# A change to a kernel

A Trainium2 kernel in Tile for eight cores. Each change is traced through the code before it is run; then its result is given, and at the end why.

## The inputs

From the reference program:

~~~python
D_MODEL = 1024
BATCH = 1
SEQ = 512
DEPTH = 2
N_HEADS = 16
HEAD_DIM = D_MODEL // N_HEADS
N_KV_HEADS = 4
GROUP = N_HEADS // N_KV_HEADS
ROT_DIM = HEAD_DIM // 4
ROPE_THETA = 500000.0
WINDOW = 128
BLOCK = 128
CONV_WIDTH = D_MODEL
CONV_K = 3
D_FF = -(-8 * D_MODEL // (3 * 256)) * 256
Q_W = N_HEADS * HEAD_DIM
KV_W = N_KV_HEADS * HEAD_DIM
IN_COLS = Q_W + 2 * KV_W + 3 * CONV_WIDTH + 2 * D_MODEL
RMS_EPS = 1e-6
NEG_INF = -1e30
kernel_name = "hybrid_gated_swa_shortconv_encoder"
_drawn_inputs = setup_float32
def setup_float32(seed: int = 0) -> dict:
    key = jax.random.key(0)
    ks = jax.random.split(key, 16)
    f32 = jnp.float32
    def nrm(k, shape, fan_in):
        return jax.random.normal(k, shape, f32) * (fan_in ** -0.5)
    def gain(k):
        return 1.0 + 0.05 * jax.random.normal(k, (DEPTH, D_MODEL), f32)
    return {
        "x": jax.random.normal(ks[0], (BATCH, SEQ, D_MODEL), f32),
        "g_pre_mix": gain(ks[1]),
        "w_in": nrm(ks[2], (DEPTH, D_MODEL, IN_COLS), D_MODEL),
        "attn_sink": 0.5 * jax.random.normal(ks[3], (DEPTH, N_HEADS), f32),
        "conv_w": nrm(ks[4], (DEPTH, CONV_K, CONV_WIDTH), CONV_K),
        "w_attn_proj": nrm(ks[5], (DEPTH, Q_W, D_MODEL), Q_W),
        "w_conv_proj": nrm(ks[6], (DEPTH, CONV_WIDTH, D_MODEL), CONV_WIDTH),
        "w_out": nrm(ks[7], (DEPTH, D_MODEL, D_MODEL), D_MODEL),
        "g_post_mix": gain(ks[8]),
        "g_pre_ffn": gain(ks[9]),
        "w_gate": nrm(ks[10], (DEPTH, D_MODEL, D_FF), D_MODEL),
        "w_up": nrm(ks[11], (DEPTH, D_MODEL, D_FF), D_MODEL),
        "w_down": nrm(ks[12], (DEPTH, D_FF, D_MODEL), D_FF),
        "g_post_ffn": gain(ks[13]),
    }
def setup_float32(seed=0):
    import zlib
    import numpy as np
    out = dict(_drawn_inputs(seed))
    spreads = {}
    factors = {'attn_sink': 8.0}
    for name, (base, spread) in spreads.items():
        noise = np.random.default_rng([zlib.crc32(name.encode()), seed]).standard_normal(out[name].shape)
        drawn = base * np.exp(spread * noise) if base else spread * noise
        out[name] = __import__('jax').numpy.asarray(drawn.astype(out[name].dtype))
    for name, factor in factors.items():
        out[name] = (out[name] * factor).astype(out[name].dtype)
    return out
def setup_inputs():
    return {k: jnp.asarray(v).astype(jnp.bfloat16) for k, v in setup_float32(0).items()}
~~~

## The kernel

This version passes the check below. Parts that the changes do not touch are left out, as marked.

~~~python
import re
import numpy as np
import ml_dtypes
from concourse import bass, mybir
_CORES = ("core_a", "core_b", "hbm")
AF = mybir.ActivationFunctionType
OP = mybir.AluOpType
BF = mybir.dt.bfloat16
F32 = mybir.dt.float32
I32 = mybir.dt.int32
G8 = [list(range(8))]
D = 1024
SEQ = 512
CH = 2
CW = SEQ // CH
NB = CW // 128
EPS = 1e-6
FK = 22
NF = 352
def input_shard_spec():
    c = _CORES
    return {
        "g_post_mix": (None, c),
        "g_pre_ffn": (None, c),
        "g_post_ffn": (None, c),
        "attn_sink": (None, c),
        "conv_w": (None, None, c),
        "w_attn_proj": (None, None, c),
        "w_conv_proj": (None, None, c),
        "w_out": (None, None, c),
        "w_gate": (None, None, c),
        "w_up": (None, None, c),
        "w_down": (None, None, c),
    }
def _consts():
    ident = np.eye(128, dtype=np.float32)
    i = np.arange(128)
    mask_prev = np.where(i[None, :] >= i[:, None], 0.0, -1e30)
    mask_next = np.where(i[None, :] <= i[:, None], 0.0, -1e30)
    swap = np.zeros((128, 128), np.float32)
    for h in range(2):
        for j in range(8):
            a, b = h * 64 + j, h * 64 + j + 8
            swap[a, b] = swap[b, a] = 1.0
    id2 = np.concatenate([np.eye(64), np.eye(64)], axis=1)
    sw2 = np.concatenate([swap[:64, :64], swap[:64, :64]], axis=1)
    dup = np.concatenate([np.concatenate([id2, sw2], axis=1), np.zeros((64, 256))], axis=0)
    return np.concatenate([ident, mask_prev, mask_next, swap, dup], axis=1).astype(ml_dtypes.bfloat16)
def _rope():
    pos = np.arange(SEQ, dtype=np.float32)
    ang = np.stack([pos * np.float32(500000.0 ** (-(2.0 * j) / 16.0)) for j in range(8)])
    cos = np.concatenate([np.cos(ang), np.cos(ang)])
# ... lines 53 to 174 stand in the diff
    ENGINES = ("PE", "DVE", "ACT", "POOL", "SP")
    TICK = 3.4133
# ... lines 177 to 182 stand in the diff
        self.slots = slots
        self.filler = None
    def add(self, name, eng, dur, deps, emit, alloc=None, uses=(), dma=None, follows=()):
        assert name not in self.at, name
        self.at[name] = len(self.ops)
        m = re.match(r"(?:send[a-z]+)?([01i])([01])(.*)", name)
        lead = bool(m) and (m.group(2) == "0" or m.group(3) in self.SHARED)
        choice = dur if isinstance(dur, dict) else {eng: dur}
        self.ops.append(
            dict(
                name=name,
                choice=choice,
                two=isinstance(dur, dict),
                deps=list(deps),
                emit=emit,
                alloc=[] if alloc is None else (alloc if isinstance(alloc, list) else [alloc]),
                uses=list(uses),
                dma=dma,
                follows=list(follows),
                lead=lead,
            )
        )
    def prepare(self):
        ops = self.ops
        n = len(ops)
        self.pred = pred = [[self.at[d] for d in o["deps"]] for o in ops]
        self.maker = maker = {k: i for i, o in enumerate(ops) for _, k in o["alloc"]}
        self.users = {k: 0 for k in maker}
        for i, o in enumerate(ops):
            for k in o["uses"]:
                self.users[k] += 1
                if maker[k] not in pred[i]:
                    pred[i].append(maker[k])
        self.head = [[self.at[d] for d in o["follows"]] for o in ops]
        self.tail = [[] for _ in ops]
        self.succ = [[] for _ in ops]
        for i in range(n):
            for j in pred[i]:
                self.succ[j].append(i)
            for j in self.head[i]:
                self.tail[j].append(i)
        self.prio = prio = [0.0] * n
        left = [len(s) for s in self.succ]
        todo = [i for i in range(n) if not left[i]]
        while todo:
# ... lines 228 to 233 left out
            prio[i] = d + max([prio[j] for j in self.succ[i]], default=0.0)
# ... lines 235 to 238 left out
    def order(self, nudge=()):
        ops, pred, succ, head, tail, maker = self.ops, self.pred, self.succ, self.head, self.tail, self.maker
        n = len(ops)
        prio = [p + self.bias * o["lead"] for p, o in zip(self.prio, ops)]
        for i, d in nudge:
            prio[i] += d
# ... lines 245 to 247 left out
        held = {c: [[0.0, None] for _ in range(k)] for c, k in self.slots.items()}
# ... lines 249 to 251 left out
        fifo = 0.0
        reader = {}
        cols = {}
        streak = {}
        TICK, PHASE = self.TICK, self.PHASE
        def rate(k):
            if k not in streak:
                if cols.get(k - 1, 0.0) >= 3060:
                    streak[k] = rate_streak(k - 1) + 1
                else:
                    streak[k] = 0
            return (0.000833, 0.000417)[1] if streak[k] == 1 else (0.000833 if streak[k] == 0 else 0.000513)
        def rate_streak(k):
            rate(k)
            return streak[k]
        def matmul(t, c):
            while c > 0:
                k = int((t + PHASE) / TICK)
                r = rate(k)
                room = (k + 1) * TICK - PHASE - t
                m = min(c, room / r + 1e-6)
                cols[k] = cols.get(k, 0.0) + m
                t += m * r
                c -= m
            return t
        out = []
        for _ in range(n):
            best = None
            for i, r in ready.items():
                o = ops[i]
                if o["alloc"]:
                    ts = sorted(
                        s[0] for s in held[o["alloc"][0][0]] if s[1] is None or users[s[1]] == 0
                    )
                    if len(ts) < len(o["alloc"]):
                        continue
                    r = max(r, ts[len(o["alloc"]) - 1])
                for e, d in o["choice"].items():
                    f = free[e]
                    t = r if r > f else f
# ... lines 292 to 301 stand in the diff
                gap = t - free["PE"]
                if self.filler and gap > 0.5:
                    f = min(
                        (s for s in held["pz"] if (s[1] is None or users[s[1]] == 0) and s[0] <= free["PE"] + 0.1),
                        key=lambda s: s[0],
                        default=None,
                    )
                    if f is not None:
                        g = free["PE"] + 0.05
                        while True:
                            k = int((g + PHASE) / TICK)
                            if g + 256 * rate(k) > t - 0.15:
                                break
                            out.append((g, n, "PE"))
                            g = matmul(g, 256)
                        f[0] = max(f[0], g)
                free["PE"] = fin = matmul(t, o["choice"][e])
            else:
                free[e] = fin = t + o["choice"][e]
            begun[i] = fin
            x = fin + self.LAT[e]
            if o["dma"] is not None:
                s = max(fifo, t + {"POOL": 0.37, "SP": 1.2}[e])
                fifo = s + o["dma"]
                x = fifo + {"POOL": 0.33, "SP": 0.9}[e]
            end[i] = x
            for c, k in o["alloc"]:
                s = min((s for s in held[c] if s[1] is None or users[s[1]] == 0), key=lambda s: s[0])
                s[0], s[1] = x, k
            for k in o["uses"]:
                users[k] -= 1
                if e != "PE":
                    reader[k] = (e, x)
                for s in held[ops[maker[k]]["alloc"][0][0]]:
                    if s[1] == k:
                        s[0] = max(s[0], x)
            for j in succ[i] + tail[i]:
                missing[j] -= 1
                if not missing[j]:
                    ready[j] = max([end[p] for p in pred[j]] + [begun[p] for p in head[j]])
# ... lines 342 to 349 left out
def kernel(tc, ins, outs):
# ... lines 351 to 355 left out
    plan = Plan({"pz": 3, "ps": 4, "pm": 1})
    add = plan.add
    T = {}
    with (
# ... lines 360 to 363 left out
        tc.psum_pool(name="pm", bufs=1) as pm,
    ):
# ... lines 366 to 372 left out
        def mt(key):
            t = T[key] = pm.tile([128, CW], F32, name="sm")
# ... lines 375 to 392 left out
        gxf = keep.tile([128, 8], F32, name="gxf")
# ... lines 394 to 396 left out
        gt = keep.tile([128, 9], F32, name="gt")
# ... lines 398 to 400 left out
        sink = keep.tile([128, 4], F32, name="sink")
        nsink = keep.tile([128, 4], F32, name="nsink")
        xR = [keep.tile([128, NB, 128], F32R, name=f"xR{c}") for c in range(CH)]
        fill = keep.tile([128, 256], BF, name="fill")
        taps = keep.tile([128, 2, 3, 128], BF, name="taps")
        win = ins["w_in"]
        kvo = (pid // 2) * 64
        col = {
# ... lines 409 to 411 left out
            "cb": pid * 128 + 1536,
            "cc": pid * 128 + 2560,
            "cx": pid * 128 + 3584,
            "ga": pid * 128 + 4608,
            "gb": pid * 128 + 5632,
        }
        W = [dict(), dict()]
        for l in range(2):
            for n in ("q", "kv", "cc", "cx", "cb", "ga", "gb", "w_conv_proj", "w_attn_proj", "w_out"):
# ... lines 421 to 424 left out
        def pieces(l, n, parts):
# ... lines 426 to 431 left out
            if n in col:
                width = 64 if n in ("k", "v") else 128
                t = W[l]["kv"] if width == 64 else W[l][n]
# ... lines 435 to 456 left out
        def load(l, n, after, parts=1, depth=2):
            for i, (dur, dst, s) in enumerate(pieces(l, n, parts)):
# ... lines 459 to 470 left out
                add(name, "SP", 1.2 if name == "load0k0" else 0.38, prev + list(after), emit, dma=dur, follows=load.queue[-1:])
# ... lines 472 to 493 left out
        uniq = {id(b): b for b in bufs.values()}.values()
        with tc.collective(replica_groups=G8, shared_outs=[b[:] for b in uniq], sems=n_sems) as cc:
            sems = list(cc.sems)
            def send_now(dst, src, pattern):
                s = sems.pop(0)
                inc = cc.remote_dma_broadcast_einops(
                    dst, src, remote_sem=s, repeat=pattern, sizes={"a": 16} if "a b" in pattern else None
                )
                return cc.wait_inc(s, inc, acquire=[dst])
# ... lines 503 to 509 left out
            def pe(name, dur, deps, f, **k):
                add(name, "PE", dur, deps, f, **k)
# ... lines 512 to 531 left out
                        w[:].bitcast(I32),
                        T[k + "ms"][:].bitcast(I32),
                        -0.5,
                        float(0x5F3759DF),
                        op0=OP.mult,
                        op1=OP.add,
                    )
                def hh():
                    h = wk(k + "h", [128, NB], F32, "nh" + k[1:])
                    for b in range(NB):
                        w = T[k + "w"][:, b : b + 1]
                        r = V.scalar_tensor_tensor(
                            h[:, b : b + 1], w, T[k + "ms"][:, b : b + 1], w, op0=OP.mult, op1=OP.mult
                        )
                    return r
                def qq():
                    q = wk(k + "q", [128, NB], F32, "nq" + k[1:])
                    return V.scalar_tensor_tensor(
                        q[:], T[k + "h"][:], -10.0 / 3.0, T[k + "h"][:], op0=OP.add, op1=OP.mult
                    )
                def fin():
                    y = wk(k + "y", [128, NB], F32R, "ny" + k[1:])
                    return V.scalar_tensor_tensor(
                        y[:], T[k + "q"][:], 5.0, T[k + "w"][:], op0=OP.add, op1=OP.mult
                    )
                p = k + "r"
                for s, d, f in (("n1", 0.072, seed), ("n3", 0.26, hh), ("n4", 0.072, qq), ("y", 0.072, fin)):
                    dve(k + s, d, [p], f)
                    p = k + s
            def pre_scale(k, recv, square):
                rsqrt(k, recv)
                def bc():
                    p = mt(k + "pb")
                    for b in range(NB):
                        i = PE.matmul(
                            p[:, b * 128 : (b + 1) * 128],
                            T[k + "y"][:, b : b + 1].broadcast_to([128, 128]),
                            identf[:],
                            start=True,
                            stop=True,
                        )
                    return i
                pe(k + "bc", 385, [k + "y"], bc, alloc=("pm", k + "pb"))
                act(
                    k + "R",
                    0.264,
                    [],
                    lambda: A.activation(wk(k + "R", [128, CW], F32, "R" + k[1:])[:], T[k + "pb"][:], AF.Copy),
                    uses=[k + "pb"],
                )
                if square:
                    act(
                        k + "R2",
                        0.264,
                        [],
                        lambda: A.activation(wk(k + "R2", [128, CW], F32, "RR" + k[1:])[:], T[k + "pb"][:], AF.Square),
                        uses=[k + "pb"],
                    )
            def sums(k, src, scale, depss, n, l, c, uses=()):
                S = T[n, l, c]
                def part(b):
                    def f(e):
                        if e == "ACT":
                            j = wk(f"{k}ja{b}", [128, 128], BF, f"sja{b}")
                            return A.activation(
                                j[:], src()[:, b, :], AF.Square, scale=scale, accum_out=S[:, b, 0:1]
                            )
                        j = wk(f"{k}jd{b}", [128, 128], BF, f"sjd{b}")
                        return V.scalar_tensor_tensor(
                            j[:],
                            src()[:, b, :],
                            scale * scale,
                            src()[:, b, :],
                            op0=OP.mult,
                            op1=OP.mult,
                            accum_out=S[:, b, 0:1],
                        )
                    eng = {"ACT": 0.26} if uses else {"ACT": 0.293, "DVE": 0.263}
                    add(f"{k}s{b}", None, eng, depss[b] + ["sums0"], f, uses=uses)
                for b in range(NB):
                    part(b)
                send(
                    f"send{n}{l}{c}",
                    [k + "s0", k + "s1"],
                    lambda: bufs[n, l, c][:],
# ... lines 617 to 620 left out
            def xpose(k, src, ds, g, n, l, c, idn):
# ... lines 622 to 626 left out
                pe(k + "tr", 385, ds, tr, alloc=("ps", k + "xt"))
                act(
                    k + "xg",
                    0.358,
                    ["gt"],
# ... lines 632 to 635 left out
            def mm(k, bank, half, w, rhs, deps, m=128, parts=2, xd=([], [])):
                step = 8 // parts
                prev = []
                for i in range(parts):
# ... lines 640 to 653 left out
                    name = k if i == parts - 1 else f"{k}_{i}"
                    if i == 0 and half == 0:
                        pe(name, 256 * step, deps + xd[i], f, alloc=("pz", bank))
# ... lines 657 to 659 left out
            def rowmm(k, n_ks, w, rhs, depss):
# ... lines 661 to 663 left out
                for i, (n_k, deps) in enumerate(zip(n_ks, depss)):
# ... lines 665 to 680 left out
                    name = k if k0 == total else f"{k}_{i}"
                    if i == 0:
                        pe(name, 256 * n_k, deps, f, alloc=("pz", k))
# ... lines 684 to 688 left out
            def post(k, l, c, gi, n, nxt, xdep):
# ... lines 690 to 698 left out
                for b in range(NB):
                    def up(b=b):
                        return V.scalar_tensor_tensor(
                            xR[c][:, b, :],
                            T[k + "pg"][:, b, :],
                            T[k + "y"][:, b : b + 1].bitcast(F32),
                            xR[c][:, b, :].bitcast(F32),
# ... lines 706 to 711 left out
                xpose(k2, lambda b: xR[c][:, b, :], [k + "x0", k + "x1"], g, nn, nl, c, identf[:])
                sums(k2, lambda: xR[c][:].bitcast(F32), 8.0 / 3.0 / 32.0, [[k + "x0"], [k + "x1"]], nn + "s", nl, c)
            def final(k, l, c, n_ks, w, rhs, depss):
                S = T["fs", l, c]
                for b in range(NB):
# ... lines 717 to 720 left out
                    for i, (n_k, deps) in enumerate(zip(n_ks, depss)):
# ... lines 722 to 734 left out
                        if i == 0:
                            pe(name, 128 * n_k, deps, f, alloc=("pz", kb + "p"))
# ... lines 737 to 744 left out
                    act(kb + "s", 0.26, ["sums0", kb + "p"], sq, uses=[kb + "p"])
# ... lines 746 to 791 left out
                    dve(kb + "pg", 0.2, ["gpost1", kb + "p", kb + "s"], pg, uses=[kb + "p"])
                    def up(kb=kb, b=b):
                        o = wk(kb + "xo", [128, 128], BF, "xo" + kb[1:])
                        return V.scalar_tensor_tensor(
                            o[:], T[kb + "pg"][:], T[kb + "y"][:], xR[c][:, b, :].bitcast(F32), op0=OP.mult, op1=OP.add
# ... lines 797 to 812 left out
            def gain(n, l):
                i = 8 if n == "pre_mix" else l
                return gt[:, i : i + 1]
# ... lines 816 to 821 left out
            dve("fill0", 0.2, [], ones)
            def act0():
                d = A.dma_start(out=gx[:], in_=ins["g_pre_mix"][0].rearrange("(p k) -> p k", p=128))
                A.activation(wk("act0", [1, 128], BF, "act0")[:], onesb[:], AF.Tanh)
                return d
            act("act0", 2.4, ["fill0"], act0)
# ... lines 828 to 833 left out
            sp("id", 0.1, lambda: SP.dma_start(out=cst[:, 0:128], in_=cdram[:, 0:128]))
            xload(1)
            xload(2)
            dve("init", 0.14, ["id"], lambda: V.tensor_copy(identf[:], ident))
            def sums0():
# ... lines 839 to 843 left out
            dve("sums0", 0.7, [], sums0)
            dve("gxf", 0.08, ["act0"], lambda: V.tensor_copy(gxf[:], gx[:]))
            def g_pe():
                p = mt("pg")
                return PE.matmul(p[:, 0:9], gv[:], ident[0:9, 0:9], start=True, stop=True)
            pe("g_pe", 220, ["gvl0", "gvl1", "gvl2", "id"], g_pe, alloc=("pm", "pg"))
            dve("gt", 0.1, [], lambda: V.tensor_copy(gt[:], T["pg"][:, 0:9]), uses=["pg"])
            def mk_taps():
                for l in range(2):
                    for i in range(3):
                        r = V.tensor_scalar(taps[:, l, i, :], ident, gt[:, 2 + 3 * l + i : 3 + 3 * l + i], None, op0=OP.mult)
                return r
            dve("taps", 1.0, ["gt"], mk_taps)
            for h in range(2):
# ... lines 858 to 866 left out
                pe(f"gp_pe{h}", 470, [f"gpl{h}", "fill0"], gp_pe, alloc=("ps", f"pg{h + 1}"))
# ... lines 868 to 880 left out
            def sk_pe():
                p = mt("psk")
                return PE.matmul(p[:, 0:4], onesb[:], sk1[:], start=True, stop=True)
            pe("sk_pe", 220, ["skl", "fill0"], sk_pe, alloc=("pm", "psk"))
            def sk():
                V.tensor_copy(sink[:], T["psk"][:, 0:4])
                return V.tensor_scalar(nsink[:], T["psk"][:, 0:4], -1.0, None, op0=OP.mult)
            dve("sink", 0.2, [], sk, uses=["psk"])
            def tab0():
                V.memset(tab[:, 0, :], 1.0)
                return V.memset(tab[:, 1, :], 0.0)
            dve("tab0", 0.8, [], tab0)
            load(0, "k", [], 1, 99)
            load(0, "v", [], 1, 99)
            for h in range(2):
                sp(
# ... lines 897 to 901 left out
                    ["tab0"],
# ... lines 903 to 906 left out
            sp("skl", 0.01, lambda: SP.dma_start(
                out=sk1[:], in_=ins["attn_sink"][:, :].flatten().rearrange("(o f) -> o f", o=1)))
            sp("gvl0", 0.01, lambda: SP.dma_start(
                out=gv[2:8, :], in_=ins["conv_w"][:, :, :].rearrange("l k c -> (l k) c")))
            sp("gvl1", 0.01, lambda: SP.dma_start(out=gv[0:2, :], in_=ins["g_pre_ffn"][:, :]))
            sp("gvl2", 0.01, lambda: SP.dma_start(out=gv[8:9, :], in_=ins["g_pre_mix"][1:2, bass.ds(pid * 128, 128)]))
            for c in range(CH):
                for j in range(4):
                    k = f"i{c}t{j}"
                    for b in range(NB):
# ... lines 917 to 929 left out
                        if b == 0:
                            pe(f"{k}_{b}", 256, [x, "id"], tr, alloc=("ps", k))
                        else:
                            pe(f"{k}_{b}", 300, [x, f"{k}_0"], tr, uses=[k])
                    for i in range(2):
                        kk = 2 * j + i
                        def xev(e, kk=kk, i=i, k=k, c=c):
                            s = T[k][:, i * CW : (i + 1) * CW]
                            if e == "ACT":
                                return A.activation(xT[c][:, kk, :], s, AF.Copy, scale=gxf[:, kk : kk + 1])
                            return V.tensor_scalar(xT[c][:, kk, :], s, gxf[:, kk : kk + 1], None, op0=OP.mult)
                        add(f"i{c}e{kk}", None, {"ACT": 0.358, "DVE": 0.39}, ["gxf", f"{k}_1"], xev, uses=[k])
# ... lines 942 to 954 left out
            for n in ("cc", "cx", "cb", "ga", "gb"):
                load(0, n, [], 1, 99 if n in ("cc", "cx") else 4)
# ... lines 957 to 959 left out
            for c in range(CH):
                dve(
                    f"xR{c}",
                    0.2,
                    ["xin"],
                    lambda c=c: V.tensor_copy(xR[c][:], xin[:, c * NB : (c + 1) * NB, :]),
# ... lines 966 to 980 left out
            def layer(l):
                kr, vn, uu = f"{l}kr", f"{l}vn", f"{l}u"
                def shared():
                    wk(kr, [128, SEQ], BF, "kr")
                    wk(vn, [128, 4, 64], BF, "Vn")
                    u = wk(uu, [128, SEQ + 2], BF, "u")
                    V.memset(u[:, 0:1], 0.0)
                    return V.memset(u[:, SEQ + 1 : SEQ + 2], 0.0)
                dve(f"sh{l}", 0.14, ["01osb", "00cw", "01cw"] if l else [], shared)
                for c in range(CH):
                    first_half(l, c, kr, vn, uu)
                for c in range(CH):
                    second_half(l, c)
            def first_half(l, c, kr, vn, uu):
# ... lines 995 to 1000 left out
                for n, bank, half in (
                    ("kv", "b0", 0),
                    ("q", "b0", 1),
                    ("cc", "b1", 0),
                    ("cx", "b1", 1),
                    ("cb", "b2", 0),
                    ("ga", "b3", 0),
                    ("gb", "b3", 1),
                ):
                    w = W[l][n]
                    ld = loaded(l, "k") + loaded(l, "v") if n == "kv" else loaded(l, n)
# ... lines 1012 to 1021 left out
                def R():
                    return T[k + "xR"]
                def qkv():
                    return V.tensor_tensor(
                        wk(k + "qkv", [128, 2, CW], BF, "qkv" + k[1:])[:],
# ... lines 1027 to 1030 left out
                dve(k + "qkv", 0.6, [k + "xR", k + "kv", k + "q"], qkv, uses=[k + "b0"])
                for t, trig in (("rc", cos), ("rs", sin)):
                    dve(
                        k + t,
                        0.335,
                        [k + "qkv"] + (["tab0", "tab1", "tab2"] if l == 0 else []),
                        lambda t=t, trig=trig: V.tensor_tensor(
                            wk(k + t, [128, 2, CW], BF, t + k[1:])[:],
                            T[k + "qkv"][:],
# ... lines 1040 to 1043 left out
                def rot(n, half, m, a, b, dst):
                    def f():
                        p = st(k + n + "p")
                        PE.matmul(p[:, 0:CW], a, T[k + "rc"][0:m, half, :], start=True, stop=False)
                        return PE.matmul(p[:, 0:CW], b, T[k + "rs"][0:m, half, :], start=False, stop=True)
                    pe(k + n + "p", 720 if n == "k" else 512, [k + "rc", k + "rs"] + (["cst"] if l == 0 else []), f, alloc=("ps", k + n + "p"))
# ... lines 1050 to 1054 left out
                rot("k", 0, 64, id2, sw2, lambda: T[kr][:, cs])
                rot("q", 1, 128, ident, swap, lambda: wk(k + "qr", [128, CW], BF, "qr" + k[1:])[:])
                def vt():
                    p = st(k + "vt")
                    for b in range(NB):
                        r = PE.matmul(
                            p[:, b * 64 : (b + 1) * 64],
                            T[k + "qkv"][64:128, 0, b * 128 : (b + 1) * 128],
# ... lines 1063 to 1067 left out
                pe(k + "vt", 128, [k + "qkv"], vt, alloc=("ps", k + "vt"))
                def vnb(e):
                    dst = T[vn][:, c * NB : (c + 1) * NB, :].rearrange("p b d -> p (b d)")
                    if e == "ACT":
                        return A.activation(dst, T[k + "vt"][:, 0:128], AF.Copy)
                    return V.tensor_copy(dst, T[k + "vt"][:, 0:128])
                add(k + "vn", None, {"ACT": 0.16, "DVE": 0.2}, [f"sh{l}"], vnb, uses=[k + "vt"])
# ... lines 1075 to 1082 left out
                ev(
                    "ccr",
                    "cc",
                    [k + "xR2", k + "cx"],
                    lambda: T[k + "xR2"][:],
                    lambda: wk(k + "ccr", [128, CW], BF, "ccr" + k[1:])[:],
                )
                ev(
                    "uu",
                    "cx",
                    [k + "ccr", f"sh{l}"],
                    lambda: T[k + "ccr"][:],
                    lambda: T[uu][:, 1 + c * CW : 1 + (c + 1) * CW],
                )
                ev(
                    "cbr",
                    "cb",
                    [k + "xR"],
                    lambda: R()[:],
                    lambda: wk(k + "cbr", [128, CW], BF, "cbr" + k[1:])[:],
                )
                o = c * CW
                def cw():
                    p = st(k + "cw")
                    for i in range(3):
                        r = PE.matmul(
                            p[:, 0:CW], taps[:, l, i, :], T[uu][:, o + i : o + i + CW], start=(i == 0), stop=(i == 2)
                        )
                    return r
                pe(k + "cw", 768, ["taps", f"{l}0uu", f"{l}1uu"], cw, alloc=("ps", k + "cw"))
                dve(
                    k + "cv",
                    0.335,
                    [k + "cbr"],
                    lambda: V.tensor_tensor(T[k + "cbr"][:], T[k + "cw"][:, 0:CW], T[k + "cbr"][:], op=OP.mult),
                    uses=[k + "cw"],
                )
                send(f"sendv{l}{c}", [k + "cv"], lambda: bufs["v", l, c][:], lambda: T[k + "cbr"][:])
                def gg():
                    t = wk(k + "gg", [128, 2, CW], BF, "gg" + k[1:])
# ... lines 1123 to 1128 left out
                dve(k + "gg", 0.6, [k + "ga", k + "gb", k + "xR"], gg, uses=[k + "b3"])
                act(
                    k + "tg",
                    0.52,
                    [k + "gg"],
                    lambda: A.activation(T[k + "gg"][:], T[k + "gg"][:], AF.Tanh, scale=0.5),
                )
                for b in range(NB):
# ... lines 1137 to 1150 left out
                    def sc(bs=bs, k0=k0, k1=k1, nk=nk, g=g, kb_=kb_):
                        p = [st(f"{kb_}{h}S") for h in range(2)]
                        for h in range(2):
                            hs = slice(h * 64, (h + 1) * 64)
                            r = PE.matmul(
                                p[h][:, 0 : nk * 128],
                                T[k + "qr"][hs, bs],
                                T[kr][hs, k0 * 128 : k1 * 128],
# ... lines 1159 to 1174 left out
                    pe(
                        kb_ + "S",
                        128 * (nk + 2 * (nk - 1)) + 200,
                        [k + "qr"] + [x + "kr" for x in need],
                        sc,
                        alloc=[("ps", f"{kb_}{h}S") for h in range(2)],
# ... lines 1181 to 1204 left out
                    dve(
                        kb_ + "nm",
                        0.08,
                        [f"{kb_}0mx", f"{kb_}1mx", "sink"],
                        lambda kb_=kb_: V.scalar_tensor_tensor(
# ... lines 1210 to 1217 left out
                    dve(
# ... lines 1219 to 1221 left out
                        lambda kb_=kb_: V.tensor_tensor(
                            T[kb_ + "es"][:], T[kb_ + "nm"][:], sink[:, 2 * l : 2 * l + 2], op=OP.add
# ... lines 1224 to 1231 left out
                    dve(
# ... lines 1233 to 1235 left out
                        lambda kb_=kb_: V.tensor_tensor(
# ... lines 1237 to 1245 left out
                    for h in range(2):
# ... lines 1247 to 1260 left out
                        pe(i + "pt", 128 * nk, [i + "dg", i + "P"], ptr, alloc=("ps", i + "pt"))
# ... lines 1262 to 1267 left out
                        def pv(i=i, h=h, bs=bs, k0=k0, nk=nk, first=(b == 0 and h == 0)):
                            if first:
                                st(k + "oT")
                            for j in range(nk):
                                r = PE.matmul(
                                    T[k + "oT"][h * 64 : (h + 1) * 64, bs],
                                    T[vn][:, k0 + j, :],
# ... lines 1275 to 1279 left out
                        d = [i + "PT"] + [x + "vn" for x in need]
                        if b == 0 and h == 0:
                            pe(i + "pv", 128 * nk, d, pv, alloc=("ps", k + "oT"))
                        else:
                            pe(i + "pv", 128 * nk, d + [f"{k}a00pv"], pv, uses=[k + "oT"])
                act(
                    k + "osb",
                    0.264,
                    [f"{k}a{b}{h}pv" for b in range(NB) for h in range(2)],
                    lambda: A.activation(wk(k + "osb", [128, CW], BF, "osb" + k[1:])[:], T[k + "oT"][:, 0:CW], AF.Copy),
                    uses=[k + "oT"],
                )
                send(f"sendo{l}{c}", [k + "osb"], lambda: bufs["o", l, c][:], lambda: T[k + "osb"][:])
            def second_half(l, c):
                k = f"{l}{c}"
                for n, w, m, g in (("zc", "w_conv_proj", "m2", 1), ("za", "w_attn_proj", "m1", 0)):
                    src = bufs["v" if n == "zc" else "o", l, c]
                    mm(
# ... lines 1298 to 1302 left out
                        [f"send{'v' if n == 'zc' else 'o'}{l}{c}"] + loaded(l, w),
                    )
                    dve(
                        k + m,
                        0.335,
                        [k + n, k + "tg"],
                        lambda n=n, m=m, g=g: V.scalar_tensor_tensor(
                            wk(k + m, [128, CW], BF, m + k[1:])[:],
                            T[k + "gg"][:, g, :],
# ... lines 1312 to 1318 left out
                dve(
                    k + "mi",
                    0.2,
                    [k + "m1", k + "m2"],
                    lambda: V.tensor_tensor(
                        T[k + "m1"][:], T[k + "m1"][:], T[k + "m2"][:], op=OP.add
                    ),
                )
                send(f"sendm{l}{c}", [k + "mi"], lambda: bufs["m", l, c][:], lambda: T[k + "m1"][:])
                rowmm(k + "mp", [8], W[l]["w_out"], bufs["m", l, c], [[f"sendm{l}{c}"] + loaded(l, "w_out")])
                xdep = [f"xR{c}"] if l == 0 else []
# ... lines 1330 to 1332 left out
                for j in range(3):
# ... lines 1334 to 1336 left out
                    for half, (n, w) in enumerate((("g", "w_gate"), ("u", "w_up"))):
# ... lines 1338 to 1346 left out
                        dve(
                            kj + n + "r",
                            0.335,
                            [kj + "g", kj + "u", k + "yR"],
                            lambda n=n, kj=kj, m=m: V.tensor_tensor(
                                wk(kj + n + "r", [128, CW], BF, f"f{n}r" + kj[1:])[0:m, :],
                                T[kj + n][0:m, :],
                                T[k + "yR"][0:m, :],
# ... lines 1355 to 1401 left out
                rowmm(k + "fp", [8, 8, 6], W[l]["w_down"], bufs["f", l, c], fd)
                post(k + "f", l, c, 2 + l, "fs", ("x", 1, gain("pre_mix", 1)), [])
            for n in ("k", "v", "q", "cc", "cx", "cb", "ga", "gb"):
# ... lines 1405 to 1411 left out
            def filler():
                if "fill0" not in last:
# ... lines 1414 to 1421 left out
~~~

## The check

Each version is built for the chip and then run in the instruction-level simulator with its race detector on. The run must end, and the outputs must be finite and agree with the reference within bounds. A version can fail by a data race, a semaphore race, a deadlock, NaN or inf, wrong values, a read of memory that it has not written, or a refusal by the build. The simulator fills memory that was never written with NaN and refuses most reads of bytes that still belong to an earlier tile. Tile gives a tile its slot at its first write; tiles of one tag take their slots in the order in which the code first writes them, while other ready work may be reordered; a deadlock over slots is found when the kernel is built.

## Change 1, to the kernel above

~~~diff
--- before.py
+++ after.py
@@ -53,122 +53,27 @@
     sin = np.concatenate([np.sin(ang), -np.sin(ang)])
     return np.concatenate([cos, sin], axis=1).astype(ml_dtypes.bfloat16)
 NUDGE = {
-    "fill0": -20.75, "act0": -10.75, "xrow0": 13, "id": 3.5, "xrow1": 12, "xrow2": 10.5, "init": -1.5,
-    "sums0": -1.25, "gxf": 2.25, "g_pe": 1.75, "gt": 54, "taps": -54, "gp_pe0": -121.25, "gpost0": 9.25,
-    "gp_pe1": -41.75, "gpost1": 22.25, "sk_pe": -6.75, "sink": -4, "tab0": -3, "load0k0": 15.5, "load0v0":
-    9.25, "tab1": -3.5, "tab2": -13.75, "load0q0": 45.5, "xrow3": 17.5, "skl": 5.5, "gvl0": 9.25, "gvl1":
-    9.25, "gvl2": -15, "i0t0_0": -49.5, "i0t0_1": -34.75, "i0e0": 8.75, "i0e1": -94, "i0t1_0": 23.75,
-    "i0t1_1": -0.25, "i0e2": -2.5, "i0e3": -10.25, "i0t2_1": -30.75, "i0e4": -10.25, "i0e5": 0.75, "i0t3_0":
-    1.25, "i0t3_1": 1.5, "i0e6": -7.75, "i0e7": -4.25, "i0s0": 4.5, "i1t0_0": -0.5, "i1t0_1": 4.5, "i1e0":
-    1.75, "i1e1": -39, "i1t1_0": 4.25, "i1t1_1": -0.5, "i1e2": -33, "i1e3": -0.75, "i1t2_0": 18.25, "i1t2_1":
-    49.75, "i1e4": -63.75, "i1e5": -56.75, "i1t3_0": 7, "i1t3_1": 11, "i1e6": -16.75, "i1e7": -2, "i1s0":
-    -33.25, "i1s1": -27, "load0cc0": 32.75, "load0cx0": 25.5, "load0cb0": 0.5, "load0ga0": 7, "load0gb0":
-    -10.25, "xR0": 7.5, "xR1": -1.75, "gpl0": 9, "gpl1": 1.5, "load0w_conv_proj0": 18.5, "load0w_attn_proj0":
-    27.75, "load0w_out0": -12, "load0w_out1": -7.75, "load0w_gate0": 6.5, "load0w_gate1": 6.5, "load0w_gate2":
-    6.5, "load0w_gate3": 23.25, "load0w_up0": 34, "load0w_up1": 7.25, "load0w_up2": 13.25, "load0w_up3": 20.5,
-    "load0w_down0": 52.5, "load0w_down1": 35.5, "load0w_down2": 8.5, "load0w_down3": 46.25, "load0w_down4":
-    14, "load0w_down5": 51.5, "load0w_down6": 6, "load0w_down7": 24.75, "load0w_down8": 8.75, "load0w_down9":
-    -1.25, "load0w_down10": 4.5, "load0w_down11": 5.75, "load0w_down12": 4, "load0w_down13": 32.75,
-    "load0w_down14": -13.5, "load0w_down15": 3, "load1k0": -2, "load1k1": -1.25, "load1v1": -2, "load1q0":
-    15.5, "load1q1": -9.25, "load1q2": 10, "load1q3": 7.75, "load1cc0": -12.25, "load1cc1": 5.75, "load1cc2":
-    -24.25, "load1cc3": 35.25, "load1cx1": -9.25, "load1cx2": -7.75, "load1cx3": -34.5, "load1cb0": -10.75,
-    "load1cb1": -44, "load1cb2": -24.5, "load1ga0": -3.5, "load1ga1": 19.75, "load1ga2": -39.5, "load1ga3":
-    -13, "load1gb0": -4.75, "load1gb1": 0.5, "load1gb2": -9.75, "load1gb3": -30, "load1w_conv_proj0": 10,
-    "load1w_conv_proj1": -10.75, "load1w_attn_proj0": -2.5, "load1w_attn_proj1": -31, "load1w_out0": 4.5,
-    "load1w_out1": 11.75, "load1w_gate0": -2.5, "load1w_gate2": -18.75, "load1w_gate3": -14.25, "load1w_up0":
-    -3.25, "load1w_up2": 3.5, "load1w_down0": -11.25, "load1w_down4": -0.75, "load1w_down5": -14.5,
-    "load1w_down6": 4.25, "load1w_down7": -12.5, "load1w_down8": 18.75, "load1w_down9": -13, "load1w_down10":
-    -43, "load1w_down11": -14.5, "load1w_down12": -36.25, "load1w_down13": 27.25, "load1w_down14": -37.75,
-    "load1w_down15": -10, "sh0": 3.25, "00xn1": 16, "00xn3": 7.25, "00xn4": 30.75, "00xy": -23.25, "00xbc":
-    -8, "00xR": -3.25, "00xR2": 1, "00kv_0": 16.75, "00kv": -3.75, "00q_0": 12.5, "00q": -0.25, "00cc_0":
-    21.75, "00cx_0": -384, "00cx": 9.5, "00cb_0": -3, "00cb": -5.25, "00ga_0": -248.75, "00ga": 4.5, "00gb_0":
-    10.5, "00gb": 3.25, "00qkv": -11.75, "00rc": 0.25, "00rs": -28.5, "00kp": 8, "00kr": 11.5, "00qp": -3.75,
-    "00qr": 0.25, "00vt": 4, "00vn": -17.5, "00ccr": 3.5, "00uu": -26, "00cbr": -3.5, "00cw": -19.75,
-    "sendv00": -6.5, "00tg": 7.5, "00a0S": 84.5, "00a00mx": 7.75, "00a00P": -14.25, "00a01mx": -10.75,
-    "00a01P": -9, "00a0sm": 9.5, "00a0es": -0.5, "00a0den": -11.5, "00a0rec": -4.5, "00a00dg": -46, "00a00pt":
-    0.25, "00a00PT": -18.5, "00a00pv": -12, "00a01dg": -10, "00a01pt": 29.25, "00a01PT": 2, "00a01pv": 4.5,
-    "00a1S": 8.5, "00a10mx": -22, "00a10P": -19.5, "00a11mx": 1.75, "00a11P": -4.5, "00a1nm": -10.25,
-    "00a1sm": 7.25, "00a1es": -2.5, "00a1den": -11, "00a1rec": -3.25, "00a10dg": -1.5, "00a10PT": -11.5,
-    "00a10pv": -10.75, "00a11dg": 8.75, "00a11pt": 4.5, "00a11PT": -18, "00osb": 8.25, "sendo00": -4, "01xr":
-    7.25, "01xn1": 13.5, "01xn3": -4.25, "01xn4": 18, "01xy": -11.25, "01xbc": -1.75, "01xR": -9.5, "01xR2":
-    30, "01kv_0": -16.5, "01kv": -19.5, "01q_0": -12.75, "01q": -8.25, "01cc_0": -215.5, "01cx_0": 10.25,
-    "01cx": 10.75, "01cb_0": 1.5, "01cb": -2, "01ga_0": -137.25, "01gb_0": -49.75, "01gb": -86.5, "01qkv":
-    -28, "01rc": -21.25, "01rs": 11.5, "01kp": 5.75, "01kr": -10.75, "01qp": 1.5, "01qr": -2.25, "01vn": 1.75,
-    "01uu": -9.5, "01cbr": -24, "01cw": -40.25, "01cv": -11.25, "sendv01": -11.5, "01gg": 1.25, "01tg":
-    -69.75, "01a0S": -32.5, "01a00mx": -9, "01a00P": -1.75, "01a01mx": -2.25, "01a01P": -1, "01a0nm": 18.25,
-    "01a0es": -25.25, "01a0den": -9.5, "01a0rec": 3.5, "01a00dg": -8.5, "01a00pt": -58, "01a00PT": -2,
-    "01a00pv": -10.75, "01a01dg": -14, "01a01pt": 37.5, "01a01PT": -7.5, "01a01pv": 5.75, "01a1S": -35.25,
-    "01a10mx": -9.25, "01a10P": -0.75, "01a11mx": 36, "01a11P": -17.25, "01a1nm": 26.75, "01a1sm": 5.75,
-    "01a1es": 21.25, "01a1den": 11.5, "01a10dg": 10.75, "01a10pt": 4.75, "01a10PT": 10.75, "01a10pv": -1,
-    "01a11dg": 2.75, "01a11pt": 13.75, "01a11PT": 38.75, "01a11pv": 15.25, "01osb": 5.25, "sendo01": -46,
-    "00zc_0": -1, "00zc": 36, "00m2": -2, "00za_0": 9.5, "00za": -8.5, "00m1": 7.25, "00mi": 4.75, "sendm00":
-    -12, "00ms0": -41.75, "00ms1": -6.5, "sendms00": -6.75, "00mr": 20.5, "00mn1": 4, "00mn4": -1.75, "00my":
-    3.5, "00mpg": -4.5, "00mx0": 1.25, "00mx1": 69, "00mnxg": -3.5, "sendy00": 6.5, "sendys00": -9.75, "00yr":
-    -22.75, "00yn1": 4.25, "00yn3": 5.25, "00yn4": -23.25, "00yy": 1.75, "00ybc": 20, "00yR": -19, "00j0g_0":
-    4.75, "00j0g": 2, "00j0gr": 10, "00j0u": -27.5, "00j0ur": -33.25, "00j0a": -12, "00j0f": 0.25, "sendf000":
-    -1.75, "00j1g_0": -24, "00j1g": -15.5, "00j1gr": -101.25, "00j1u_0": -71, "00j1u": -3, "00j1ur": 17.25,
-    "00j1t": 9.75, "00j1a": -1.5, "00j1f": 15.25, "sendf001": -15, "00j2g_0": 4.5, "00j2g": -46.75, "00j2gr":
-    -1.75, "00j2u_0": -76.25, "00j2u": 9.25, "00j2ur": 8.25, "00j2t": 16.75, "00j2a": 8.75, "00j2f": 3.75,
-    "sendf002": 18.75, "00fp_0": -28.75, "00fp_1": 24.25, "00fp": -4.25, "00fs0": 4.25, "00fs1": 7.25,
-    "sendfs00": -3.75, "00fr": -3, "00fn1": -27, "00fn3": 10.75, "00fn4": 6.5, "00fy": -2.75, "00fpg": -1.25,
-    "00fx0": 14, "00fx1": 18.25, "00fntr": -10.25, "00fnxg": 10.25, "sendx10": -18.5, "00fns0": 0.25,
-    "00fns1": -16.75, "sendxs10": 20.5, "01zc_0": 13, "01zc": 3.75, "01m2": -7.25, "01za_0": 3.25, "01za":
-    -5.25, "01mi": -7.75, "sendm01": -30.25, "01mp": 10.5, "01ms0": -49.75, "01ms1": 1, "sendms01": -13.5,
-    "01mr": -21.25, "01mn1": -14.75, "01mn3": 5, "01mn4": -20.75, "01my": 22.5, "01mpg": -15, "01mx0": -31.5,
-    "01mx1": 12, "01mnxg": 4.5, "sendy01": -5.5, "01mns0": -9.25, "01mns1": -16.5, "01yr": 0.25, "01yn1":
-    13.75, "01yn3": 8.5, "01yn4": -0.75, "01yy": -0.5, "01ybc": 15, "01yR": -13.75, "01j0g_0": -14.5, "01j0g":
-    -16, "01j0gr": 4.5, "01j0u_0": -1, "01j0u": -25.75, "01j0ur": 4.25, "01j0t": 24.25, "01j0f": -7.25,
-    "sendf010": -14, "01j1g_0": -53.75, "01j1g": -13.75, "01j1gr": 7, "01j1u_0": -13.75, "01j1u": -29.5,
-    "01j1ur": -7.75, "01j1t": 0.5, "01j1a": -6, "01j1f": -9.25, "sendf011": -14, "01j2g_0": 4.25, "01j2g":
-    -21.25, "01j2gr": -6.25, "01j2u_0": -3, "01j2u": -37.5, "01j2ur": 5, "01j2t": 5.5, "01j2a": 10.75,
-    "01j2f": -0.5, "sendf012": -16.75, "01fp_0": -75, "01fp_1": -15.5, "01fp": -22.25, "01fs1": 15.25,
-    "sendfs01": 15.25, "01fr": 38.75, "01fn1": 10.75, "01fn3": 7.75, "01fn4": 0.25, "01fy": 13, "01fpg": -21,
-    "01fx0": -18.75, "01fx1": 1.25, "01fntr": 6.25, "01fnxg": 1.75, "sendx11": 17, "01fns0": 2, "01fns1":
-    1.25, "sendxs11": -25.25, "sh1": -6.25, "10xr": 1, "10xn1": 59.25, "10xn3": 3.25, "10xn4": 2.5, "10xy": 3,
-    "10xbc": -10.25, "10xR": -8.25, "10xR2": -44.25, "10kv_0": -7.25, "10kv": -0.75, "10q_0": -0.25, "10q":
-    38.5, "10cc_0": -44.25, "10cc": 1.75, "10cx_0": 16.25, "10cx": -4.75, "10cb_0": 14.25, "10cb": -1.5,
-    "10ga_0": 2.5, "10ga": -2.75, "10gb_0": -15.75, "10gb": -35.25, "10qkv": 18.75, "10rc": -1, "10rs": 8.25,
-    "10kp": 3.75, "10kr": 4.25, "10qp": -1.5, "10qr": 5.25, "10vn": 0.75, "10ccr": 26.75, "10uu": -1, "10cbr":
-    -2.5, "10cw": 10.5, "10cv": -54.25, "sendv10": 32.75, "10gg": 6.5, "10a0S": 15.25, "10a00mx": 9.75,
-    "10a00P": -5, "10a01mx": -9.5, "10a01P": -22, "10a0nm": -32.25, "10a0sm": 13.75, "10a0es": -27, "10a0den":
-    -4.25, "10a0rec": 21, "10a00dg": -1.25, "10a00pt": -3.5, "10a00PT": 15.25, "10a00pv": -7, "10a01dg": -5.5,
-    "10a01pt": -8, "10a01PT": 5.25, "10a01pv": 3.25, "10a1S": 48, "10a10mx": 1, "10a10P": -24, "10a11mx":
-    -3.5, "10a11P": -3, "10a1nm": -2, "10a1sm": -23.75, "10a1es": 18.25, "10a1den": -4.25, "10a1rec": 6.5,
-    "10a10dg": -4, "10a10pt": 38.25, "10a10PT": 3, "10a10pv": 1.5, "10a11dg": -8, "10a11pt": -7, "10a11PT":
-    -25.75, "10a11pv": -4.25, "10osb": 6.75, "sendo10": -29.25, "11xr": 2.75, "11xn1": 1.5, "11xn4": -20.75,
-    "11xbc": 1.5, "11xR": 11, "11xR2": 5.75, "11kv_0": 6.5, "11cc_0": -2.5, "11cc": -33, "11cx_0": 12.25,
-    "11cx": 7.5, "11cb_0": -15.25, "11cb": 14, "11ga_0": 2.75, "11ga": -31.75, "11gb_0": -34, "11gb": 3.5,
-    "11qkv": 12.75, "11rs": 15.25, "11kp": 11, "11kr": 13, "11qp": -138.25, "11qr": -1.25, "11vt": 2, "11vn":
-    -2.25, "11ccr": 10.5, "11uu": -24.75, "11cbr": 10, "11cw": 14.25, "11cv": -3, "sendv11": -9, "11gg": 7.75,
-    "11tg": -10.5, "11a0S": 7.75, "11a00mx": -3.5, "11a00P": 8.75, "11a01mx": 10.25, "11a01P": -13.25,
-    "11a0nm": -8.25, "11a0sm": 11.25, "11a0es": -0.25, "11a0den": -7.25, "11a0rec": -0.75, "11a00dg": -2.5,
-    "11a00pt": 15, "11a00pv": 3.25, "11a01dg": -3.5, "11a01pt": 3.5, "11a01PT": 7.75, "11a01pv": 22.75,
-    "11a1S": 4.5, "11a10mx": 5.5, "11a10P": 43.25, "11a11mx": 51.25, "11a11P": -27.75, "11a1nm": 2, "11a1sm":
-    5.75, "11a1es": 47.75, "11a1den": -1.25, "11a1rec": 12.75, "11a10pt": 0.25, "11a10PT": 0.5, "11a10pv":
-    15.5, "11a11dg": 17.25, "11a11pt": -1.75, "11a11PT": -6.5, "11a11pv": 7, "11osb": 11.25, "sendo11":
-    -27.75, "10zc_0": 10.5, "10zc": 6.5, "10m2": -22.75, "10za_0": -3.75, "10za": -10.75, "10m1": -9.75,
-    "10mi": 40.75, "sendm10": -27, "10mp": 6.25, "10ms0": -23, "10ms1": -6.5, "sendms10": 9.25, "10mr": -7.75,
-    "10mn1": 9.25, "10mn3": 1.75, "10mn4": -13.75, "10my": -2, "10mpg": -1.25, "10mx0": -0.25, "10mx1": 37.25,
-    "10mntr": 20.75, "10mnxg": 0.75, "10mns0": -25.5, "10mns1": -4.75, "sendys10": 3.75, "10yr": -6.25,
-    "10yn1": -7, "10yn3": -5.75, "10yn4": 30.5, "10yy": -14.25, "10ybc": 6.75, "10yR": -5.5, "10j0g_0": 3,
-    "10j0g": 83, "10j0gr": -0.25, "10j0u_0": -6, "10j0u": -18.5, "10j0ur": -0.5, "10j0t": 13, "10j0a": 13.75,
-    "10j0f": -16.5, "sendf100": -12, "10j1g_0": -12, "10j1g": -14, "10j1gr": -7.5, "10j1u_0": -6.5, "10j1u":
-    -7.75, "10j1t": -2.75, "10j1a": -41.5, "10j1f": -21.25, "sendf101": 9.25, "10j2g_0": -2.75, "10j2g": -6,
-    "10j2gr": 10, "10j2u_0": 24.75, "10j2u": -3.25, "10j2ur": 9.5, "10j2t": -2.25, "10j2a": 5.5, "10j2f": -5,
-    "sendf102": 44, "10fp_0": -104, "10fp_1": -24.25, "10fp": -27.25, "10fs0": -10.75, "10fs1": 0.5,
-    "sendfs10": -31.5, "10fr": -16.75, "10fn1": 5.5, "10fn3": 18, "10fn4": 57.75, "10fy": -5.25, "10fpg":
-    -7.25, "10fx0": -2, "10fx1": 13, "sendout100": -11, "store00": 15.5, "store01": -36.75, "11zc_0": 18,
-    "11m2": 2.75, "11za_0": -1.5, "11za": -7.75, "11m1": 22, "sendm11": -15, "11mp": 7.5, "11ms1": 48.5,
-    "sendms11": -4.75, "11mn1": 17, "11mn3": 17.75, "11mn4": 8, "11my": -3.75, "11mx0": -1.5, "11mx1": 80.75,
-    "11mntr": 71.25, "11mnxg": 8.75, "sendy11": -5.25, "11mns0": -13.25, "11mns1": 8.25, "sendys11": -5,
-    "11yr": -11.25, "11yn1": -22.5, "11yn3": 11.75, "11yn4": 9, "11ybc": 6.75, "11yR": 3, "11j0g_0": 34.25,
-    "11j0g": 4.25, "11j0gr": 51.25, "11j0u_0": -87.75, "11j0u": 17.5, "11j0ur": 26.75, "11j0t": 23, "11j0a":
-    8.5, "11j0f": 11.5, "sendf110": 2.75, "11j1g_0": 38, "11j1g": 57.25, "11j1gr": 4.25, "11j1u_0": 6.75,
-    "11j1u": 25.75, "11j1ur": 35.5, "11j1t": 13.25, "11j1a": 8.75, "11j1f": 27, "sendf111": -23.5, "11j2g_0":
-    -52, "11j2g": 4, "11j2gr": 35.25, "11j2u_0": -25.75, "11j2u": 21, "11j2ur": -120.25, "11j2t": 32.25,
-    "11j2f": 40, "sendf112": 40, "11fp_0": 6.5, "11fp_1": 17.25, "11fp": -21.25, "11fs1": -6.75, "sendfs11":
-    -91, "11fn1": -13.75, "11fn3": -18.75, "11fn4": 12.25, "11fy": -11.25, "11fpg": 12, "11fx0": -36.25,
-    "11fx1": 14, "sendout110": -2.5, "store10": -14.5, "sendout111": 9, "store11": -11.75,
+    "act0": -0.25, "xrow1": -0.75, "gpost1": 1.5, "load0v0": -2.5, "tab1": -2, "i1t2_0": 5.5, "load0cx0":
+    -4.5, "load0ga0": -5.75, "load0w_out1": 2.5, "load0w_up1": 1, "load0w_up3": -3.75, "load0w_down6": -1.5,
+    "load0w_down7": 3.25, "load0w_down9": 4.25, "load1k0": 2.5, "load1k1": 2.5, "load1cc0": -8.25, "load1cx1":
+    -3.75, "load1ga0": -5.75, "load1ga1": -3.75, "load1w_attn_proj0": 2.5, "load1w_up1": -2.25, "00xn1": 0.25,
+    "00cc_0": 3.25, "00vt": 5, "00gg": -0.75, "00a0nm": 3, "00a0rec": 3, "sendo00": 6.25, "01kv": -7.75,
+    "01rs": 2.5, "01gg": -0.75, "01a0rec": 3, "01a00pv": -7, "01a1nm": -3.75, "00m2": 4, "00yR": 0.75,
+    "sendf000": -0.75, "sendfs00": -0.25, "00fntr": -0.5, "sendx10": -10.25, "sendm01": 3.5, "sendys01": 4.75,
+    "01yR": 0.75, "01j1u": 4.5, "01j2g_0": 1.75, "01j2u_0": -0.75, "sendfs01": 1, "01fn1": 3.5, "01fns1":
+    -4.75, "10cc": -1.5, "10ga": -1, "10kp": -2.5, "10a01mx": -2.75, "10a0rec": 3, "10a00PT": 1.75, "10a00pv":
+    2, "10a10pt": 2, "10a11pt": 0.75, "10a11pv": 1, "11xbc": -1, "11cx_0": 4, "11kp": -3.75, "11qr": 1.25,
+    "11cw": -0.75, "11a0S": -5.25, "11a00mx": -5.25, "11a01mx": -5.25, "11a01P": -5.25, "11a0nm": -5.25,
+    "11a0sm": -5.25, "11a0es": -5.25, "11a0den": -5.25, "11a0rec": -2.25, "11a00dg": -5.25, "11a00pt": -5.25,
+    "11a00PT": 1.25, "11a00pv": -5.25, "11a01dg": -5.25, "11a01pt": 2, "11a01PT": -5.25, "11a01pv": -5.75,
+    "11a1S": -5.25, "11a10mx": -5.25, "11a10P": -5.25, "11a11mx": -5.25, "11a11P": -5.25, "11a1nm": -5.25,
+    "11a1sm": -1.25, "11a1es": -5.25, "11a1den": -5.25, "11a1rec": -5.25, "11a10dg": -5.25, "11a10pt": -5.25,
+    "11a10PT": -5.25, "11a10pv": -5.25, "11a11dg": -5.25, "11a11pt": -5.25, "11a11PT": -5.25, "11a11pv":
+    -5.25, "10zc_0": -4, "10zc": 4.25, "10za": 1, "10my": 4.5, "10yr": 3.5, "10ybc": -1, "10j0u_0": 1.5,
+    "10j1g_0": 0.5, "10j1g": -2.25, "10j1u": 0.25, "10j2g_0": -0.75, "sendfs100": -0.25, "sendfs101": -0.25,
+    "11mi": 2.25, "11mx0": 0.75, "11j1g_0": 3.75, "11j1g": -0.5, "11j1u_0": -1.75, "11j1u": -0.5, "11j1ur":
+    -0.5, "sendf111": -8, "11j2u_0": -1, "11j2f": 0.5, "sendfs110": -0.25, "11f0r": -4, "sendfs111": 2.75,
+    "store11": 11.25,
 }
 class Plan:
     LAT = {"PE": 0.2, "DVE": 0.13, "ACT": 0.15, "POOL": 0.13, "SP": 0.0}
@@ -177,6 +82,7 @@
     PHASE = 1.73
     SHARED = "kv kv_0 q q_0 qkv rc rs kp kr vt vn xr xn1 xn3 xn4 xy xbc xR".split()
     bias = 4.0
+    beta = 0.04
     def __init__(self, slots):
         self.ops = []
         self.at = {}
@@ -292,10 +198,10 @@
                     for k in o["uses"]:
                         if k in reader and reader[k][0] != e and reader[k][1] > t:
                             t = reader[k][1]
-                    k = (t, -prio[i], d, i, e)
+                    k = (t - self.beta * prio[i], -prio[i], d, i, e, t)
                     if best is None or k < best:
                         best = k
-            t, _, _, i, e = best
+            _, _, _, i, e, t = best
             o = ops[i]
             del ready[i]
             if e == "PE":
~~~

### Trace

1. Hunks in order.
 - `NUDGE`: the table of per-operation offsets shrinks to about 130 entries. No tile, shape, semaphore or bank is named; it changes `prio[i] += d` only. Keys such as "init", "sums0", "sh1", "00xbc" disappear.
 - `beta = 0.04`: a new class constant of `Plan`.
 - The selection key: `(t, -prio[i], d, i, e)` becomes `(t - self.beta * prio[i], -prio[i], d, i, e, t)`, unpacked by `_, _, _, i, e, t = best`. This alters the sequence in which every operation is emitted, and so the first-write order of each pool tag (`pz` 3, `ps` 4, `pm` 1, the work tiles), and the order of `sems.pop(0)`.

2. Does the unpack match the tuple? Six fields go in: shifted time, -prio, d, i, e, t. Six names come out, with `i` fourth, `e` fifth, `t` sixth. The following code reads `o = ops[i]`, `free[e]` and `t` as the real start, not the shifted one. `i` settles ties before `e`, and one operation has at most one entry per engine. The bookkeeping is correct.

3. Can an operation now be emitted before an input it names? Candidates come from `ready`, and `ready[j]` is set only when `missing[j]` reaches 0, decremented through `succ[i] + tail[i]` of emitted operations. With beta 0.04, a priority of 100 shifts a key by 4 µs, which changes the choice only among ready operations. Named dependencies stay ordered on any schedule.

4. Time need no longer rise from pick to pick: one pick may start at 12 and the next at 9 on another engine. Per engine, `t = r if r > f else f` with `free[e] = fin` keeps starts rising. For a slot, `s[1] is None or users[s[1]] == 0` demands that every reader of the earlier tile was already emitted, and `r = max(r, ts[len(o["alloc"]) - 1])` puts the start after its release. Whether the list is kept in pick order or sorted by start is in lines left out; both orders respect dependencies and slot intervals.

5. Could greedy picking run out of slots, leaving `best` None? `ps`, 4 slots: chunk accumulators 00oT and 01oT may hold 2; a score pair takes the other 2 at once (`alloc=[... for h in range(2)]`, tested by `len(ts) < len(o["alloc"])`). Score tiles drain into SBUF without another `ps` tile, so `pt` then gets one. `pz`, 3 slots: 00fp and 01fp can hold two while waiting for their last f piece; one stays for `j2g`/`j2u`. In the last layer `final` takes one per block, so 10f0p, 10f1p and 11f0p could fill all three, but a block requires 10j2 still unemitted while 11's first f piece has already been sent; 10j2 is ready far earlier and carries a higher priority. Unlikely, not excluded by arithmetic.

6. Tags reused across layers: is a layer 1 tile first written before the last layer 0 reader is emitted? `sh1` names "01osb", "00cw", "01cw", not "00osb". It memsets only `u`, whose readers are 00cw and 01cw, both named. The `kr` tile is first written by 10kr, which descends from sendx10, which descends from 00fp, 00za, sendo00 and so 00osb. `vn` names `sh{l}`, hence 01osb, and has the same chain for 00osb. That question is settled by data flow, without the old bias.

7. Semaphores: `s = sems.pop(0)` runs in emission order. The order depends on constants and names, never on `pid`, so all eight cores pair sends with the same semaphores. Each send takes its own from the list, and `cc.wait_inc(s, inc, acquire=[dst])` belongs to that send. Buffer sharing through `uniq` is decided in lines left out.

8. Now reads with no named writer, where the old time-first order could have been the protection. `pre_scale` reads `identf[:]` in `bc`, declared as `pe(k + "bc", 385, [k + "y"], bc, ...)`. Its writer is `dve("init", 0.14, ["id"], ... V.tensor_copy(identf[:], ident))`. No printed dependency list names "init". If none does, its priority is about 0.27 and its key is nearly its bare start time, while other DVE work is brought forward by several microseconds.

9. Trace that suspicion. "init" becomes ready when the "id" load lands, after the first x row. `sums0`, `xev`, `taps`, `xR0` all have long tails and beat it. The first `bc`, 00xbc, comes after the first two x rows, the two sums and five small DVE steps. While the two sums are running, "init" can win: its key is `free["DVE"]`, against start minus 0.04 times the remaining path for 00xr. For a path near 100 µs an idle lead of about 4 µs suffices; a shorter lead lets 00xr, the rsqrt steps and then 00xbc go first, and the matmul would read `identf` unwritten. The head of `rsqrt` (which defines "…r"), where such a dependency could stand, and two stretches of `prepare` are left out. The fault is possible but cannot be shown from the printed lines.

10. Other constants: `sums` names "sums0"; `xpose` names "gt"; `cw` names "taps"; `rc` names the tab operations; `rot` names "cst" for layer 0; `xev` names "gxf"; `nm` names "sink"; the layer 0 `xR` update has `xdep`. Each first read has its writer as a predecessor.

11. Operand rules: no instruction, shape or dtype changes. An operation offered on ACT or DVE may switch engine, but both branches, such as `vnb` and `xev`, already exist and both engines may read PSUM. Same-bank accesses of two engines are ordered by the tile dependencies, not by the plan.

12. Weighing: pick order remains a valid serial order for everything named, with slots and semaphores consistent. The riskiest access is 00xbc's read of `identf`, with no printed closing line, only modelled times (the send's latency, should a send come before it) and possibly an unseen dependency; failing that, an unwritten read would come first. A slot stall is a smaller risk. The forecast is that the reordered plan passes.

Verdict before the run: it passes the check (chance of passing: 62 in 100).

### Result

The version read memory that it had not written, or went out of bounds.

~~~text
concourse.bass_interp.WorkerFailure: Worker process crashed during simulation: 1 (exit code 1), 2 (exit code 1), 3 (exit code 1), 5 (exit code 1), 6 (exit code 1), 7 (exit code 1), 8 (exit code 1)
Worker 1 raised RuntimeError: Attempt to read data for sbuf tensor identf_123 (id: 18) accessed memory that's uninitialized
(The other workers' errors are in this exception's `raised`, and on stderr.)
~~~

## Trying a fix

Steps 8 and 9 found it: worker 1's `identf_123` (id: 18) is the tile that "init" writes and `bc` reads, while `bc` names only `k + "y"`. The beta key set it off. The repair names "init" there and in `xpose`, which also reads `identf`.

~~~diff
--- before.py
+++ after.py
@@ -478,5 +478,5 @@
                         )
                     return i
-                pe(k + "bc", 385, [k + "y"], bc, alloc=("pm", k + "pb"))
+                pe(k + "bc", 385, [k + "y", "init"], bc, alloc=("pm", k + "pb"))
                 act(
                     k + "R",
@@ -531,5 +531,5 @@
                         i = PE.matmul(p[:, b * 128 : (b + 1) * 128], src(b), idn, start=True, stop=True)
                     return i
-                pe(k + "tr", 385, ds, tr, alloc=("ps", k + "xt"))
+                pe(k + "tr", 385, ds + ["init"], tr, alloc=("ps", k + "xt"))
                 act(
                     k + "xg",
~~~

A plan can no longer emit a `bc` or `tr` before "init", so `identf` is written first. "init" now inherits the long path behind 00xbc and moves forward on DVE; this shifts later picks and could bring a slot stall or show another undeclared read in a left-out part. The other printed constants have named or inherited writers, and no tile, slot or semaphore is added, so a pass is likelier than not. Chance of passing: 84 in 100.

The patched version passed the check.

The patched version passed, which bears out that the missing order on "init" was the fault. It was not run on a chip. The `bc` edge cures it and gives up only the freedom to place "init" late; the new key and table stay. The `xpose` edge was not tested alone and adds no order to the printed calls in `post`, which already descend from `bc`. The run shows no further place to mend.

## Why change 1 failed

`Plan.order` knows only declared dependencies, and Tile derives synchronization from the order in which instructions are emitted, so a read emitted before its only write waits for nothing. The rule comes from code and message; that no left-out line, such as the head of `rsqrt`, orders "init" before the read is inferred from the failure. Before the change, only the time-first key `(t, -prio[i], d, i, e)` put the copy first. A chip would be harmed too: the matmul would multiply by leftover bytes (not run).

The trace in hindsight. Step 12 went wrong. Steps 8 and 9 had reached the pair, yet step 12 forecast a pass, leaning on "the send's latency", although no send comes before 00xbc. Step 9 left the fault open without summing any path, and compared "init" chiefly with the chain of 00xr. The key is global: ready operations on every engine compete, and each DVE pick pushes `free["DVE"]` later. The missing successor showed that no printed line ordered the pair, and the printed 0.14 duration and `beta` showed that "init" would be left behind; an order resting only on modelled times was what the change rewrote.

Steps 8 and 10 also missed that the `xpose` calls in `post` pass `identf[:]` without naming "init". They descend from `bc` through `xR` and `gg`.

Step 6 called the reuse of tags settled, but its chain for `kr` reaches only 00osb. The score reads of `kr` in chunk 01 are not on it, and whether 10kr names `sh1` stands in lines left out. No run failed there.

The slot stall of step 5 did not occur: the failing program reached simulation, and the patched version, which keeps the same key, passed.

To carry over. When a change alters how a planner picks among ready operations, list for each tile its writer and first reader, and require a declared dependency path between them. Suspect first a setup write that nothing names, since a key weighted by remaining path leaves it behind.
